# Hybrid mixer, expert layer and two modulated attention blocks for 512 tokens

A Trainium2 kernel in Tile, and a series of changes to it. Each change is traced through the code, then its result is given.

The kernel carries 512 tokens of width 1024 through a recurrent and attention mixer, a product-key expert layer, and two modulated blocks of neighbourhood and sliding-window attention with convolutional feed-forward parts. Projections run on TensorE with operands split into F32R high and low parts; ScalarE does activations and PSUM copies, VectorE most of the arithmetic, and GpSimd and the sync queue the DMAs. The generator `modulation` streams `w_mod` through two `mraw` slots into a single `mod` PSUM slot and is advanced one step at a time by `fill`, so that it runs in between other work. A relative-position bias is computed into `t5ln`, stored to the DRAM tile `t5d`, broadcast into `t5b`, and read back as diagonal windows `wh` by `da_scores`. Tile pools give out the slots, and recorded reads and writes of each tile produce the semaphore waits that order engines and DMAs.

## The inputs

The reference program's inputs, by name, type and shape:

~~~text
x: float32 [1, 512, 1024]
norm1_g: float32 [1, 1024]
w_in: float32 [1, 1024, 3080]
conv_w: float32 [1, 4, 512]
conv_b: float32 [1, 512]
wq_m: float32 [1, 4, 128, 128]
wk_m: float32 [1, 4, 128, 128]
ig_b: float32 [1, 4]
fg_b: float32 [1, 4]
mh_norm_g: float32 [1, 4, 128]
skip_m: float32 [1, 4, 128]
qn_g: float32 [1, 8, 64]
kn_g: float32 [1, 8, 64]
rel_bias: float32 [32, 8]
w_out: float32 [1, 1024, 1024]
norm2_g: float32 [1, 1024]
w_query: float32 [1, 1024, 2048]
sub_keys1: float32 [1, 8, 128, 128]
sub_keys2: float32 [1, 8, 128, 128]
expert_u: float32 [1, 16384, 1024]
expert_v: float32 [1, 16384, 1024]
c_2: float32 [1, 1024]
ctx_2: float32 [1, 256, 1024]
c_ctx_2: float32 [1024]
w_mod_2: float32 [2, 1024, 6144]
b_mod_2: float32 [2, 6144]
g_attn_2: float32 [2, 1024]
g_ffn_2: float32 [2, 1024]
na_w_qkv_2: float32 [1, 1024, 3072]
na_g_q_2: float32 [1, 64]
na_g_k_2: float32 [1, 64]
na_rpb_2: float32 [1, 16, 15, 31]
na_w_o_2: float32 [1, 1024, 1024]
swa_w_qkv_2: float32 [1, 1024, 1536]
swa_g_q_2: float32 [1, 64]
swa_g_k_2: float32 [1, 64]
swa_sink_2: float32 [1, 16]
swa_w_o_2: float32 [1, 1024, 1024]
ga_w_qkv_2: float32 [0, 1024, 1536]
ga_g_q_2: float32 [0, 64]
ga_g_k_2: float32 [0, 64]
ga_w_o_2: float32 [0, 1024, 1024]
ffn_w_up_2: float32 [2, 1024, 5632]
ffn_conv_w_2: float32 [2, 3, 5632]
ffn_conv_b_2: float32 [2, 5632]
ffn_w_down_2: float32 [2, 2816, 1024]
~~~

## The kernel

This version passes the check below. Parts that the changes do not touch are left out, as marked.

~~~python
import math
from contextlib import ExitStack
import numpy as np
import concourse.bass as bass
import concourse.tile as tile
from concourse import mybir
from concourse._compat import with_exitstack
F32 = mybir.dt.float32
F32R = mybir.dt.float32r
BF16 = mybir.dt.bfloat16
U32 = mybir.dt.uint32
AF = mybir.ActivationFunctionType
OP = mybir.AluOpType
AX = mybir.AxisListType
PS = bass.MemoryType.PSUM
DR = bass.MemoryType.DRAM
T = 512
D = 1024
KT = D // 128
NEG = -1.0e30
NA_FIRST = (0, 1, 3, 4)
EPS = 1e-6
def t5_bucket(d):
    n, mx = 32, 2048
    e = n // 2
    nf = np.maximum(d, 1).astype(np.float32)
    large = e + (np.log(nf / np.float32(e)) / np.log(mx / e) * (n - e)).astype(np.int32)
    large = np.minimum(large, n - 1)
    return np.where(d < e, d, large)
def na_layout():
    def tile_(kind, n):
        r = np.repeat(np.arange(8), 16)
        if kind == "b":
            return r, n * 16 + np.tile(np.arange(16), 8)
        r8, w = np.repeat(np.arange(8), 8), np.tile(np.arange(8), 8)
        return np.concatenate([r8, r8]), np.concatenate([n * 16 + 8 + w, (n + 2) * 16 + w])
    seq = [tile_("b", 0), tile_("b", 1), tile_("m", 0), tile_("m", 1), tile_("b", 2), tile_("b", 3)]
    qr, qw = np.repeat(np.arange(8), 16), np.tile(np.arange(16), 8)
# ... lines 39 to 50 left out
def const_arrays():
# ... lines 52 to 80 left out
    tab = np.stack([np.concatenate([cos, cos], 1), np.concatenate([-sin, sin], 1)], 1)
    c["rope"] = np.ascontiguousarray(tab.reshape(4, 128, 2, 64).transpose(1, 0, 2, 3))
    c["iota4"] = np.broadcast_to(np.repeat(np.arange(128), 4).astype(f), (128, 512)).copy()
    c["rank16"] = np.broadcast_to(np.repeat(np.arange(16), 128).astype(f), (128, 2048)).copy()
    return c
@with_exitstack
def body(ctx: ExitStack, tc: tile.TileContext, a: dict, out: bass.AP, dbg=None, stop=None):
    nc = tc.nc
    dbg = dbg or {}
    def dump(name, t):
        if name in dbg:
            for k in range(dbg[name].shape[1]):
                nc.gpsimd.dma_start(dbg[name][:, k], t[:, k])
    ve, se, pe, gp, sy = nc.vector, nc.scalar, nc.tensor, nc.gpsimd, nc.sync
    def pool(stack, name, bufs=1, **kw):
        return stack.enter_context(tc.tile_pool(name=name, bufs=bufs, **kw))
# ... lines 97 to 104 left out
    WB = 4
    def acc(name="acc", n=512):
        return ph["acc"].tile([128, n], F32, name=name, tag="acc")
    def mix(shape, name="mix", tag="mix"):
        return ph[tag].tile(shape, F32, name=name, tag=tag)
    def t2(n=T, name="t2", p=128):
        return tp.tile([p, n], F32, name=name, tag="t2")
    def at(n, name):
        return ph["at"].tile([128, n], F32, name=name, tag="at")
    class Cols:
        def __init__(self, tiles):
            self.tiles = tiles
        def __getitem__(self, ix):
            return self.tiles[ix[1]][(ix[0],) + tuple(ix[2:])]
    def x_tiles(name):
        return Cols([xp.tile([128, T], F32, name=name, tag="X%d" % k) for k in range(KT)])
    def split_tile(tag, kt=KT):
        return hx.tile([128, kt, T], F32R, name="h" + tag, tag="h" + tag)
    def cload(pl, name, shape, dt=F32):
        t = pl.tile(shape, dt, name=name)
        gp.dma_start(t, a[name])
        return t
    cp.tile([128, 8], F32, name="pad")
    sm.tile([128, 24], F32, name="pads", bufs=1)
    ident = cp.tile([128, 128], F32, name="ident")
    gp.memset(ident, 0.0)
    gp.affine_select(ident, ident, [[-1, 128]], OP.not_equal, 1.0, base=0, channel_multiplier=1)
    ones = cp.tile([128, 128], F32, name="ones")
    ve.memset(ones, 1.0)
    def split(src, shape, pl, tag, bufs=None):
        kw = {} if bufs is None else {"bufs": bufs}
        hi = pl.tile(shape, F32R, name=tag + "h", **kw)
        lo = pl.tile(shape, F32R, name=tag + "l", **kw)
        split_into(hi, lo, src)
        return hi, lo
    def split_into(hi, lo, src):
        se.activation(hi, src, AF.Copy)
        ve.tensor_tensor(lo, src, hi.bitcast(F32), OP.subtract)
    def wload(src, shape):
        raw = wp.tile(shape, F32, name="wraw", bufs=3)
        sy.dma_start(raw, src)
        return raw
    def wunit(src):
        return split(wload(src, [128, KT, 128]), [128, KT, 128], wp, "w", WB)
    def mm3(ps, wh, wl, xh, xl):
        n = len(wh)
        for i in range(n):
            pe.matmul(ps, wh[i], xh[i], start=i == 0, stop=False)
            pe.matmul(ps, wh[i], xl[i], start=False, stop=False)
            pe.matmul(ps, wl[i], xh[i], start=False, stop=i == n - 1)
    def proj(ps, w, h, ks=range(KT)):
        (wh, wl), (hh, hl) = w, h
        for k in ks:
            pe.matmul(ps, wh[:, k], hh[:, k], start=k == 0, stop=False)
            pe.matmul(ps, wh[:, k], hl[:, k], start=False, stop=False)
            pe.matmul(ps, wl[:, k], hh[:, k], start=False, stop=k == KT - 1)
    def proj_many(jobs):
        for k in range(KT):
            for ps, w, h in jobs:
                proj(ps, w, h, [k])
    def nat_load(src, n):
        m = 1024 // n
        return [split(wload(src[i], [128, m, n]), [128, m, n], wp, "w", WB) for i in range(KT // m)]
    def nat_many(jobs):
        for k in range(KT):
            for ps, (hh, hl), t, w in jobs:
# ... lines 171 to 173 left out
                for i in range(nt):
                    s = slice((t + i) * 128, (t + i + 1) * 128)
                    for x, y in ((hh, wh), (hl, wh), (hh, wl)):
                        pe.matmul(ps[:, i], x[:, k, s], y, start=k == 0 and i == 0 and x is hh and y is wh,
                                  stop=k == KT - 1 and i == nt - 1 and y is wl)
    def nat_proj(ps, h, t, w):
        nat_many([(ps if len(ps.shape) == 3 else ps.unsqueeze(1), h, t, w)])
    def newton(y, v, t):
        ve.tensor_tensor(t, y, y, OP.mult)
        ve.scalar_tensor_tensor(t, t, -0.5, v, OP.mult, OP.mult)
        ve.scalar_tensor_tensor(y, t, 1.5, y, OP.add, OP.mult)
    def rsqrt(y, v, t):
        se.activation(y, v, AF.Ln)
        se.activation(y, y, AF.Exp, scale=-0.5)
        newton(y, v, t)
    def token_rstd(xt, n):
# ... lines 190 to 202 left out
        v = sm.tile([128, nt], F32, name="nv")
        y = sm.tile([128, nt], F32, name="ny")
        w = sm.tile([128, nt], F32, name="nw")
# ... lines 206 to 208 left out
        for t in range(nt):
            pe.matmul(bc[:, t * 128:(t + 1) * 128], y[:, t:t + 1].to_broadcast([128, 128]), ident,
                      start=True, stop=True)
        return bc
    def norm_split(xt, n, gcol, hh, hl, shift=None, order=None, keep=False):
        with tc.high_priority():
            norm_first(xt, n, gcol, hh, hl, shift, order, keep)
# ... lines 216 to 230 left out
    def pipeline(items, *stages):
        run([(it, stages) for it in items])
# ... lines 233 to 240 left out
    def soft(it):
        n, w = it["n"], it.get("w", it["n"])
        den = [expo(sb, w, nm) for sb, nm in zip(it["sb"], it["nm"])]
        for sb, d in zip(it["sb"], den):
            scale_rows(sb, n, d)
    pin = tc.keep_in_program_order
    def spread(xs, ys):
        out, n = [], 0
        for i, x in enumerate(xs):
            out.append(x)
            while n < len(ys) and n * len(xs) < (i + 1) * len(ys):
                out.append(ys[n])
                n += 1
        return out
    def head_stats(ps3, g):
        sq = t2(g * 64, "hsq").rearrange("p (g c) -> p g c", c=64)
        se.activation(sq, ps3, AF.Square)
        v = sm.tile([128, g], F32, name="hv", bufs=3)
        y = sm.tile([128, g], F32, name="hy", bufs=3)
# ... lines 260 to 264 left out
    def head_apply(out3, ps3, g, v, y):
        w = sm.tile([128, g], F32, name="hw")
        newton(y, v, w)
        ve.tensor_tensor(out3, ps3, y.unsqueeze(2).to_broadcast([128, g, 64]), OP.mult)
    def transpose(ps, src):
        pe.transpose(ps, src, ident[:src.shape[0], :src.shape[0]])
    def expo(sb, w, nm):
        den = sm.tile([128, 1], F32, name="den", bufs=6)
        se.activation(sb[:, :w], sb[:, :w], AF.Exp, scale=-1.0, bias=nm, accum_out=den)
        return den
    def scale_rows(sb, n, den):
        ve.reciprocal(den, den)
        ve.tensor_scalar(sb[:, :n], sb[:, :n], den, None, OP.mult)
# ... lines 278 to 281 left out
    modx = cp.tile([128, 2, 48], F32, name="modx")
    modc = cp.tile([128, 2, 48], F32, name="modc")
    gmx = cp.tile([128, 2, 16], F32, name="gmx")
    gmc = cp.tile([128, 2, 16], F32, name="gmc")
    sc = cp.tile([128, KT, 32], F32, name="silc")
    ve.memset(sc, 0.0)
    cc_ = cload(cp, "ccols", [128, KT, 2])
    se.activation(sc[:, :, 0:2], cc_, AF.Silu)
    def tables(name="natural_log_exp_and_others"):
        tc.keep_in_program_order(se.preload_act_table_set(name))
    tables()
    def modulation(mp_, pmod, ly):
        bm = cload(mp_, "bmod", [128, 2, 48])
        for g in range(3):
            ps = pmod.tile([128, 512], F32, name="mod")
            for k in range(KT):
                for hf in range(2):
                    raw = mp_.tile([128, 4, 256], F32, name="mraw", bufs=2)
                    sy.dma_start(raw, a["w_mod"][ly, g, k, hf])
                    for c in range(4):
                        o = 32 * c
                        pe.matmul(ps[o:o + 32, hf * 256:hf * 256 + 256], sc[:, k], raw[:, c],
                                  start=k == 0 and hf == 0, stop=k == KT - 1 and hf == 1, tile_position=(0, o))
                if k < KT - 1:
                    yield
            rows = mp_.tile([128, 512], F32, name="mrow")
            se.activation(rows, ps, AF.Copy)
            tp = pmod.tile([128, 4, 128], F32, name="mod")
            for b_ in range(4):
# ... lines 311 to 317 left out
        for m_, gm in ((modx, gmx), (modc, gmc)):
            for i in range(2):
                ve.scalar_tensor_tensor(gm[:, ly, i * 8:i * 8 + 8], m_[:, ly, i * 24 + 8:i * 24 + 16], 1.0,
                                        c2[:, ly, i * 8:i * 8 + 8], OP.add, OP.mult)
    def fill(n=1):
        for _ in range(n):
            next(ph["mod"], None)
    b1 = ctx.enter_context(ExitStack())
    ph["acc"] = pool(b1, "pacc", 3, space=PS)
    XT = x_tiles("XT")
    for k in range(KT):
        sy.dma_start(XT[:, k], a["xT"][k * 128:(k + 1) * 128])
    with ExitStack() as mx:
        mp_ = pool(mx, "mod")
        pmod = pool(mx, "pmod", 1, space=PS)
        ho = pool(mx, "mho")
        ml_ = mx.enter_context(ExitStack())
        ph["mod"] = modulation(mp_, pmod, 0)
        hp = pool(ml_, "mh")
        wk = pool(ml_, "mwork", 2)
        ph["mix"] = pool(mx, "pmix", 3, space=PS)
        pl2 = pool(mx, "plong", 1, space=PS)
        def row(name):
            return wk.tile([4, T], F32, name=name, tag="row", bufs=4)
        t5oh = wp.tile([32, 640], F32, name="t5oh", tag="wraw", bufs=3)
        t5ln = wp.tile([8, 640], F32, name="t5ln", tag="wraw", bufs=3)
        relb = sm.tile([32, 8], F32, name="relb", bufs=1)
        gp.dma_start(t5oh, a["t5oh"])
        gp.dma_start(t5ln, a["t5ln"])
        gp.dma_start(relb, a["rel_bias"])
        t5d = dp.tile([8, 640], F32, name="t5d")
        for i in range(2):
            ps = mix([8, 320], "t5")
            pe.matmul(ps, relb, t5oh[:, i * 320:(i + 1) * 320], start=True, stop=True)
            ve.tensor_tensor(t5ln[:, i * 320:(i + 1) * 320], ps, t5ln[:, i * 320:(i + 1) * 320], OP.add)
        gp.dma_start(t5d, t5ln)
        t5b = dp.tile([8, 128, 640], F32, name="t5b")
        fill(2)
        hh, hl = split_tile("h"), split_tile("l")
        norm_split(XT, T, cols[:, 0:8], hh, hl)
        h = (hh, hl)
        g4 = cload(hp, "gbias", [36, 1])
        sel4 = cload(hp, "sel4", [4, 4, 128])
        col4 = cload(hp, "col4", [128, 4, 4])
        cmT = cload(hp, "cmaskT", [128, 128])
        wqk = cload(hp, "wqk_m", [128, 8, 128])
        zrow = hp.tile([4, 128], F32, name="zrow")
# ... lines 365 to 380 left out
        b = hp.tile([4, T], F32, name="bcum")
# ... lines 382 to 384 left out
        rw = hp.tile([36, T], F32, name="rw")
# ... lines 386 to 388 left out
        cm = hp.tile([4, T], F32, name="cmx")
# ... lines 390 to 395 left out
        wx = row("wx")
        ve.tensor_tensor(v4(wx), v4(r), cl.to_broadcast([4, 4, 128]), OP.subtract)
        se.activation(rw[32:36], wx, AF.Exp)
        ml = sm.tile([4, 4], F32, name="ml", bufs=1)
        blc = sm.tile([4, 4], F32, name="blc", bufs=1)
        ve.tensor_copy(blc, bl.rearrange("p n o -> p (n o)"))
        ve.tensor_tensor(ml, blc, cl.rearrange("p n o -> p (n o)"), OP.add)
        mp = sm.tile([4, 5], F32, name="mp", bufs=1)
        ve.memset(mp, 0.0)
        ve.tensor_tensor_scan(mp[:, 1:5], blc, ml, 0.0, OP.add, OP.max)
        ab = sm.tile([4, 8], F32, name="ab", bufs=1)
# ... lines 407 to 410 left out
        abd = sm.tile([4, 4, 8], F32, name="abd", bufs=1)
# ... lines 412 to 415 left out
        abc = hp.tile([128, 4, 8], F32, name="abc")
        ve.tensor_copy(abc.rearrange("p h n -> p (h n)"), aps)
        mpb = mp[:, 0:4].unsqueeze(2).to_broadcast([4, 4, 128])
        M = cm
        ve.tensor_tensor(v4(M), v4(cm), mpb, OP.max)
        iw = hp.tile([4, T], F32, name="iw")
# ... lines 422 to 426 left out
        rwc = hp.tile([128, 4, 36], F32, name="rwc")
# ... lines 428 to 431 left out
        cT = hp.tile([128, 4, T], F32, name="cT")
# ... lines 433 to 446 left out
        vE = hp.tile([128, 4, 4, 129], F32, name="vE")
        ve.memset(vE[:, :, :, 128:129], 1.0)
        w = nat_load(a["w_nat"][0], 512)
        for t in range(4):
            ps = acc()
            nat_proj(ps, h, t, w)
            se.activation(vE[:, t, :, 0:128], ps.rearrange("p (h c) -> p h c", h=4), AF.Copy)
        pin(sy.dma_start(t5b, t5d.unsqueeze(1).to_broadcast([8, 128, 640])))
        KS = 128 ** -0.5
        qkm = x_tiles("qkm")
        qmT, kmT = Cols(qkm.tiles[0:4]), Cols(qkm.tiles[4:8])
        for hd in range(4):
            ps = mix([128, T])
            pe.matmul(ps, wqk[:, hd], cT[:, hd], start=True, stop=True)
            se.activation(qmT[:, hd], ps, AF.Copy)
            ps = mix([128, T])
            pe.matmul(ps, wqk[:, 4 + hd], cT[:, hd], start=True, stop=True)
            se.activation(kmT[:, hd], ps, AF.Copy, scale=KS)
        CE = hp.tile([128, 3, 4, 129], F32, name="CE")
        for n in range(3):
            if n:
                fill()
            kp = mix([128, 4, 128], "kp")
            for hd in range(4):
                pe.matmul(kp[:, hd], cT[:, hd, n * 128:(n + 1) * 128], wqk[:, 4 + hd], start=True, stop=True)
            kn = wk.tile([128, 4, 128], F32, name="kn")
            ve.scalar_tensor_tensor(kn, kp, KS, rwc[:, n, 32:36].unsqueeze(2).to_broadcast([128, 4, 128]),
                                    OP.mult, OP.mult)
            for hd in range(4):
# ... lines 476 to 484 left out
        lps = pl2.tile([36, T], F32, name="den", tag="long")
        dps, sps = lps[0:4], lps[32:36]
        for hd in range(4):
            fill()
            mb = mix([128, T], "mb")
            pe.matmul(mb, sel4[:, hd], M, start=True, stop=True)
            E = t2(T, "E")
# ... lines 492 to 497 left out
            QS = t2(T, "QS")
# ... lines 499 to 503 left out
            SD = t2(T, "SD")
# ... lines 505 to 513 left out
            se.activation(q, nu, AF.Square)
            pe.matmul(sps, col4[:, hd], q, start=hd == 0, stop=hd == 3, tile_position=(0, 32))
            pe.matmul(dps, col4[:, hd], SD, start=hd == 0, stop=False)
            for n in range(1, 4):
                s = slice(n * 128, (n + 1) * 128)
                nz = sm.tile([128, 4], F32, name="nz", bufs=4)
                ve.tensor_scalar(nz, col4[:, hd], CE[:, n - 1, hd, 128:129], None, OP.mult)
                pe.matmul(dps[:, s], nz, QS[:, s], start=False, stop=hd == 3 and n == 3)
        dd = row("dd")
        ve.scalar_tensor_tensor(dd, dps, -1.0, em, OP.mult, OP.max)
# ... lines 524 to 533 left out
        ymh = ho.tile([128, 4, T], F32R, name="ymh")
        yml = ho.tile([128, 4, T], F32R, name="yml")
        qT = ho.tile([128, 4, T], F32, name="qT")
        kT = ho.tile([128, 4, T], F32, name="kT")
        vN = ho.tile([128, 4, T], F32, name="vN")
        gq = hp.tile([128, 4], F32, name="gq")
# ... lines 540 to 542 left out
        def qk_proj(it):
            if it["t"] == 0:
                wn[it["ci"]] = nat_load(a["w_nat"][it["ci"]], 512)
            it["ps"] = acc()
            nat_proj(it["ps"], h, it["t"], wn[it["ci"]])
            it["vy"] = head_stats(views(it["ps"]), 8)
        def qk_out(it):
# ... lines 550 to 554 left out
            ve.tensor_tensor(it["dst"][:, :, it["t"] * 128:(it["t"] + 1) * 128], pt,
                             it["g"].unsqueeze(2).to_broadcast([128, 4, 128]), OP.mult)
        pipeline([dict(dst=dst, ci=ci, g=gc, t=t) for dst, ci, gc in ((qT, 1, gq), (kT, 2, cols[:, 52:56]))
                  for t in range(4)], qk_proj, qk_out)
# ... lines 559 to 579 left out
        def da_scores(it):
            j, i = it["j"], it["i"]
            n = it["n"] = 128 * (i + 1)
            if i == 3:
                it["hd"]["wh"] = [whp.tile([128, T], F32, name="wh") for _ in range(2)]
                for e, wh in enumerate(it["hd"]["wh"]):
                    gp.dma_start(wh, bass.AP(tensor=t5b.tensor, offset=t5b.offset + (2 * j + e) * 128 * 640 + 127,
                                             ap=[[639, 128], [1, T]]))
            fill()
            it["st"] = st = [acc("s", n) for _ in range(2)]
            for e in range(2):
# ... lines 591 to 593 left out
            for e in range(2):
                sb = at(n, "sb")
                nm = sm.tile([128, 1], F32, name="nm", bufs=6)
# ... lines 597 to 599 left out
        def da_turn(it):
            n = it["n"]
            for sb in it["sb"]:
                pt = mix([128, n], "pt")
                for k in range(n // 128):
                    transpose(pt[:, k * 128:(k + 1) * 128], sb[:, k * 128:(k + 1) * 128])
                se.activation(sb, pt, AF.Copy)
        def da_out(it):
            j, i, hd = it["j"], it["i"], it["hd"]
            if i == 3:
                hd["ya"] = pl2.tile([128, T], F32, name="ya", tag="long")
# ... lines 611 to 621 left out
        XT = x_tiles("XT")
        for k in range(KT):
            sy.dma_start(XT[:, k], a["xT"][k * 128:(k + 1) * 128])
        y = ([ymh[:, k] for k in range(4)] + [yah[:, k] for k in range(4)],
             [yml[:, k] for k in range(4)] + [yal[:, k] for k in range(4)])
        for j in range(KT):
# ... lines 628 to 630 left out
            ve.tensor_tensor(XT[:, j], XT[:, j], ps, OP.add)
        fill(25)
    dump("xmix", XT)
    if stop == "mix":
        return
    NE, NGR, TG = 128, 4, 32
    with ExitStack() as ex:
# ... lines 638 to 642 left out
        xdr1 = dp.tile([KT, 128, T], F32, name="xdr1")
        for k in range(KT):
            sy.dma_start(xdr1[k], XT[:, k])
        norm_split(XT, T, cols[:, 8:16], hh, hl, keep=True)
        hf = XT
        ND, TS = T - 128, T // 128 - 1
        LEAD, RB = 8, 5
        gep = pool(ex, "gelu", LEAD)
        rp = pool(ex, "rows")
        rows = rp.tile([128, RB, D], F32, name="rows")
        kp = pool(pp, "keys")
        gdr = dp.tile([ND // TG, 128, NE, TG], F32, name="gdr")
        gT = kp.tile([128, T], F32, name="gT")
        eT = kp.tile([128, 2, T], BF16, name="eT")
        gt0 = ep.tile([128, ND // TG, NGR, TG], F32, name="gt")
        sgate = ep.tile([128, 128], F32, name="sgate")
        spre = ep.tile([128, 128], F32, name="spre")
        sidx = ep.tile([128, 128], U32, name="sidx")
        rank16 = cload(kp, "rank16", [128, 2048], BF16)
        r16 = rank16.rearrange("p (a h) -> p a h", a=16)
        ib16 = kp.tile([128, 4, 16, 16], BF16, name="ib16")
        ic = kp.tile([128, 4, 8, 16], U32, name="ic")
# ... lines 665 to 667 left out
        SP = [LEAD + 1 + i * 11 // 2 for i in range(20)]
        gedr = dp.tile([len(SP), 128, ND], F32, name="gedr")
        def early_products(es):
            for e in es:
                raw = wload(a["expert_u"][e], [128, KT, 128])
                ps = acc(n=ND)
                for k in range(KT):
                    pe.matmul(ps, raw[:, k], hf[:, k, :ND], start=k == 0, stop=k == KT - 1)
                    if k < KT - 1:
                        yield
                t = gep.tile([128, ND], F32, name="ge") if e < LEAD else t2(ND, "gs")
# ... lines 679 to 681 left out
                else:
                    gp.dma_start(gedr[SP.index(e)], t)
                yield
        early = early_products(list(range(LEAD)) + SP)
        def ahead(n):
            for _ in range(n):
                next(early, None)
        with ExitStack() as gx:
            mp_ = pool(gx, "mod")
            kp_ = pool(gx, "topk")
            ph["mod"] = modulation(mp_, pmod, 1)
            v16 = kp_.tile([128, 4, 16, 16], F32, name="v16")
            i16 = kp_.tile([128, 4, 16, 16], U32, name="i16")
            vc = kp_.tile([128, 4, 8, 16], F32, name="vc")
            def top16(vals, idx, src, n, tag):
                ve.max(vals[:, 0:8], src)
                ve.max_index(idx[:, 0:8], vals[:, 0:8], src)
                rest = kp_.tile([128, n], F32, name="rest" + tag, bufs=2)
                ve.match_replace(rest, vals[:, 0:8], src, -3.4e38)
                ve.max(vals[:, 8:16], rest)
                ve.max_index(idx[:, 8:16], vals[:, 8:16], rest)
            for hd in range(8):
                for half in range(2):
                    u = hd * 2 + half
                    keys = kp_.tile([128, 128], F32, name="keys", bufs=2)
                    gp.dma_start(keys, a["keys"][u])
                    ps = acc()
                    proj(ps, wunit(a["w_query"][u]), h)
                    fill(1 + half)
                    ahead(4)
                    q = t2(name="pq")
                    se.activation(q, ps, AF.Copy)
                    st = mix([128, 4, 128], "sc")
                    for t in range(4):
                        pe.matmul(st[:, t], q[:, t * 128:(t + 1) * 128], keys, start=True, stop=True)
                    for t in range(4):
                        top16(v16[:, t, u], i16[:, t, u], st[:, t], 128, "k")
                for t in range(4):
                    cand = kp_.tile([128, 112], F32, name="cand", bufs=2)
                    for c0, i0, i1, nj in ((0, 0, 4, 16), (64, 4, 16, 4)):
                        gp.tensor_tensor(cand[:, c0:c0 + (i1 - i0) * nj].rearrange("p (a b) -> p a b", b=nj),
                                         v16[:, t, 2 * hd, i0:i1].unsqueeze(2).to_broadcast([128, i1 - i0, nj]),
                                         v16[:, t, 2 * hd + 1, 0:nj].unsqueeze(1).to_broadcast([128, i1 - i0, nj]), OP.add)
                    top16(vc[:, t, hd], ic[:, t, hd], cand, 112, "c")
            for t in range(4):
                ve.tensor_tensor(vc[:, t, :, 1:], vc[:, t, :, 1:], vc[:, t, :, 0:1].to_broadcast([128, 8, 15]),
                                 OP.subtract)
                ve.memset(vc[:, t, :, 0:1], 0.0)
            gate = kp_.tile([128, 4, 8, 16], F32, name="gate")
            se.activation(gate, vc, AF.Exp)
            gs = sm.tile([128, 4, 8], F32, name="gs", bufs=1)
            ve.tensor_reduce(gs, gate, AX.X, OP.add)
            ve.reciprocal(gs, gs)
            for t in range(4):
                ve.tensor_tensor(gate[:, t], gate[:, t], gs[:, t].unsqueeze(2).to_broadcast([128, 8, 16]), OP.mult)
            for t in range(4):
                if t == TS:
# ... lines 739 to 744 left out
            htok = rp.tile([128, D], F32, name="tok")
            for i in range(2):
                tps = mix([128, 4, 128], "htp")
                for k in range(4):
                    transpose(tps[:, k], hf[:, i * 4 + k, ND:])
                se.activation(htok[:, i * 512:i * 512 + 512], tps.rearrange("p k n -> p (k n)"), AF.Copy)
            fill(25)
        with ExitStack() as gx:
            gk = pool(gx, "ghot")
            gst_ = [rows[:, :4].rearrange("p r n -> p (r n)"),
                    pool(gx, "gstage").tile([128, NE * TG], F32, name="gst")]
            iota4 = cload(gk, "iota4", [128, 512], BF16)
            i4 = iota4.rearrange("p (e t) -> p e t", t=4)
            def pair_keys(t, eng):
                tps = mix([128, 2, 128], "ktp") if t != TS else None
                icf = ic[:, t].rearrange("p h k -> p (h k)")
                cu = gk.tile([128, 128], U32, name="cu", bufs=2)
                cf = gk.tile([128, 128], F32, name="cf", bufs=1)
# ... lines 763 to 766 left out
                for half in range(2):
                    cu = gk.tile([128, 128], U32, name="cu", bufs=2)
# ... lines 769 to 772 left out
                    cb = gk.tile([128, 128], BF16, name="cb", bufs=2)
                    ve.tensor_copy(cb, cu)
                    eq = gk.tile([128, 16, 128], BF16, name="eq", bufs=1)
                    ve.tensor_tensor(eq, r16, cb.unsqueeze(1).to_broadcast([128, 16, 128]), OP.is_equal)
                    ib = ib16[:, t].rearrange("p (h f) a -> p f a h", f=2)[:, half]
                    eng.tensor_tensor(eq.rearrange("p a (h k) -> p a h k", h=8), eq.rearrange("p a (h k) -> p a h k", h=8),
# ... lines 779 to 782 left out
                    if t == TS:
                        if half == 0:
                            e1 = gk.tile([128, 128], F32, name="e1", bufs=1)
                            ve.tensor_tensor(e1, eq[:, 0], eq[:, 1], OP.add)
                        else:
                            e2 = gk.tile([128, 128], F32, name="ei", bufs=1)
# ... lines 789 to 792 left out
                    ei = gk.tile([128, 128], F32, name="ei", bufs=1)
# ... lines 794 to 799 left out
            def g_hot(it):
                tok = it["tok"]
                it["eb"] = eb = gk.tile([128, 2, 128, 4], BF16, name="eb", bufs=2)
# ... lines 803 to 807 left out
            def g_wide(it):
                eb = it["eb"]
                it["o2"] = gk.tile([128, 4, 128], F32, name="o2", bufs=3)
                se.activation(it["o2"], eb[:, 1].rearrange("p e t -> p t e"), AF.Copy)
                it["o1"] = gk.tile([128, 4, 128], F32, name="o1", bufs=3)
                (ve if it["q"] % 3 == 2 or it["q"] < 12 and it["q"] % 2 else gp).tensor_tensor(it["o1"], eb[:, 0].rearrange("p e t -> p t e"),
                                 gT[:, it["tok"]].unsqueeze(2).to_broadcast([128, 4, 128]), OP.mult)
            def g_sum(it):
                it["ps"] = mix([128, 4, 128], "gps")
                for ti in range(4):
                    pe.matmul(it["ps"][:, ti], it["o2"][:, ti], it["o1"][:, ti], start=True, stop=True)
                ahead(1 + (it["q"] % 4 == 3))
# ... lines 820 to 840 left out
        NT = ND // 128
        sums = [[pv.tile([128, 512], F32, name="pv%d%d" % (t, hf)) for hf in range(2)] for t in range(NT)]
        gts = [gt0, vp.tile([128, ND // TG, NGR, TG], F32, name="gt1")]
        def sparse():
            def row(src, k):
                r = rows[:, k % RB]
                gp.indirect_dma_start(r, None, src, bass.IndirectOffsetOnAxis(ap=sidx[:, k:k + 1], axis=0))
                return r
# ... lines 849 to 854 left out
            o = rp.tile([128, D], F32, name="tok")
# ... lines 856 to 865 left out
        def u_raw(e):
            if e < NE and e not in SP:
                uw[e] = wload(a["expert_u"][e], [128, KT, 128])
        def v_raw(e):
            if e < NE:
                raw = vp.tile([128, D], F32, name="vraw", bufs=2)
                sy.dma_start(raw, a["expert_v"][e])
                vw[e] = raw
        def gates(grp):
            if 0 < grp < NE // NGR:
                gp.dma_start(gts[grp % 2], gdr[:, :, grp * NGR:(grp + 1) * NGR].rearrange("g p e t -> p g e t"))
        def prepare(eu, ev, rows_=2):
# ... lines 878 to 882 left out
            if eu in uw:
                raw = uw.pop(eu)
                wh, wl = [wp.tile([128, KT, 128], F32R, name=n, bufs=WB) for n in ("wh", "wl")]
# ... lines 886 to 891 left out
            if ev < NE:
                raw = vw.pop(ev)
                ah, al = [vp.tile([128, ND], F32R, name=n, bufs=2) for n in ("ah", "al")]
                vh, vl = [vp.tile([128, D], F32R, name=n, bufs=3) for n in ("vh", "vl")]
# ... lines 896 to 905 left out
        def u_product(e):
            if e < NE:
                ge[e] = t = gep.tile([128, ND], F32, name="ge")
# ... lines 909 to 929 left out
        XT = x_tiles("XT")
# ... lines 931 to 962 left out
    C = 256
    CT = pool(ctx, "ctxres").tile([128, KT, C], F32, name="CT")
    for k in range(KT):
        sy.dma_start(CT[:, k], a["ctxT"][k * 128:(k + 1) * 128])
    def normed_x(ly, i, order=None):
        h = (split_tile("h"), split_tile("l"))
        norm_split(XT, T, gmx[:, ly, i * 8:i * 8 + 8], *h, modx[:, ly, i * 24:i * 24 + 8], order)
        return h
    def normed_c(pl, ly, i):
        hc = pl.tile([128, 2, KT, C], F32R, name="hc")
        hc = (hc[:, 0], hc[:, 1])
        norm_split(CT, C, gmc[:, ly, i * 8:i * 8 + 8], *hc, modc[:, ly, i * 24:i * 24 + 8])
        return hc
    def out_early(w, ox, begun, ks, n=3):
        for j in range(n):
            begun[j] = (wunit(w[j]), acc())
            for k in ks:
                proj(begun[j][1], begun[j][0], ox, [k])
                yield
# ... lines 982 to 994 left out
    def conv_ffn(ly, ctx_too):
        with ExitStack() as fx:
# ... lines 997 to 1004 left out
            NG, NJ = 2, 22
            parts = [(h, T, "fx", XT, modx)] + ([(hc, C, "fc", CT, modc)] if ctx_too else [])
            def conv(ps, n, j, name):
                y = ft.tile([128, n], F32, name=name, tag="ft")
                ve.tensor_scalar(y, ps, cv[:, 1, j:j + 1], cv[:, 3, j:j + 1], OP.mult, OP.add)
                ve.scalar_tensor_tensor(y[:, 1:], ps[:, :n - 1], cv[:, 0, j:j + 1], y[:, 1:], OP.mult, OP.add)
                ve.scalar_tensor_tensor(y[:, :n - 1], ps[:, 1:], cv[:, 2, j:j + 1], y[:, :n - 1], OP.mult, OP.add)
                return y
            def gate(ps, n, j):
                y = conv(ps, n, 22 + j, "cg")
                se.activation(y, y, AF.Silu)
                return y
            def gated(ps, n, j, g, tag):
                y = conv(ps, n, j, "ca")
                ve.tensor_tensor(y, y, g, OP.mult)
                return split(y, [128, n], fw, tag, 4)
# ... lines 1021 to 1062 left out
    def to_blocks(ap):
        return ap.rearrange("p (r c w) -> p c r w", c=4, w=16)
    def of_blocks(ap):
        return ap.rearrange("p (c r w) -> p c r w", c=4, w=16)
    tables()
    with ExitStack() as la:
# ... lines 1069 to 1078 left out
        xdr = dp.tile([KT, 128, T], F32, name="xdr")
        oTc = np_.tile([128, KT, C], F32, name="oTc")
        nmask = cload(np_, "na_mask", [128, 4, 256])
        v64 = lambda ap: ap.rearrange("p (g c) -> p g c", c=64)
        def na_proj(it):
            na_begin(it)
            nat_many([it["job"]])
            na_end(it)
        def na_begin(it):
            kind, tt, c, w = it["kind"], it["tt"], it["c"], it["s"]["w"]
            if kind not in w:
                w[kind] = nat_load(a["na_qkv"][kind * 4 + c], 256)
            it["ps"] = acc().rearrange("p (t n) -> p t n", t=2)
            it["job"] = (it["ps"], h, tt * 2, w[kind]) if tt < 2 else (it["ps"], hc, 0, w[kind])
# ... lines 1093 to 1106 left out
        def na_apply(it):
            if it["kind"] < 2:
                it["qn"] = qn = t2(name="qn")
                head_apply(v64(qn), it["ps"].rearrange("p t (g c) -> p (t g) c", c=64), 8, *it["vy"])
# ... lines 1111 to 1132 left out
        def at_scores(it):
# ... lines 1134 to 1137 left out
            if it["lat"]:
                h0 = 4 * it["c"] + 2 * p
                it["bias"] = bias = nw.tile([128, 2, 256], F32, name="bias", bufs=2)
# ... lines 1141 to 1153 left out
            for e in range(2):
                nm = sm.tile([128, 2], F32, name="nm2", bufs=6)
# ... lines 1156 to 1165 left out
        def at_turn(it):
            n = it["n"]
            for sb in it["sb"]:
                pt = mix([128, n], "pt", "pt")
                for k in range(n // 128):
                    transpose(pt[:, k * 128:(k + 1) * 128], sb[:, k * 128:(k + 1) * 128])
                se.activation(sb, pt, AF.Copy)
# ... lines 1173 to 1190 left out
        def na_state():
            return dict(qT=nw.tile([128, 2, T], F32, name="qT"), kT=nw.tile([128, 2, 6, 128], F32, name="kT"),
                        qTc=nw.tile([128, 2, C], F32, name="qTc"), kTc=nw.tile([128, 2, C], F32, name="kTc"),
                        vb=nw.tile([128, 6, 256], F32, name="vb"), vc=nw.tile([128, 2, 256], F32, name="vc"),
                        vdr=dp.tile([4, 8, 16, 256], F32, name="vdr", bufs=2), w={})
        s_ = na_state()
        h = normed_x(0, 0, (to_blocks, of_blocks))
        for k in range(KT):
            sy.dma_start(xdr[k], XT[:, k])
        oT = x_tiles("oT")
        first = [dict(kind=kind, tt=2, c=0, s=s_) for kind in (2, 1)]
# ... lines 1202 to 1214 left out
        def early():
            for j in range(6):
                split_into(ox[0][:, j], ox[1][:, j], oT[:, j])
            yield from out_early(a["na_o"], ox, begun, range(6))
# ... lines 1219 to 1230 left out
        oc = np_.tile([128, 2, KT, C], F32R, name="oc", tag="hc")
# ... lines 1232 to 1236 left out
        XT = x_tiles("XT")
        for k in range(KT):
            sy.dma_start(XT[:, k], xdr[k])
        out_proj(a["na_o"], ox, oc, 0, begun, 6)
    dump("xna", XT)
# ... lines 1242 to 1249 left out
    with ExitStack() as la:
# ... lines 1251 to 1258 left out
        rope = t2(T, "rope").rearrange("p (t u c) -> p t u c", u=2, c=64)
        gp.dma_start(rope, a["rope"])
        gswa = cload(np_, "gswa", [128, 2, 2, 64])
        ve.tensor_scalar(gswa[:, 0], gswa[:, 0], 64 ** -0.5, None, OP.mult)
        sink = cload(np_, "sink", [128, 16])
        nsink = np_.tile([128, 16], F32, name="nsink")
        ve.tensor_scalar(nsink, sink, -1.0, None, OP.mult)
        rt_ = np_.tile([128, 2, 4, 2, 64], F32, name="ropeg")
# ... lines 1267 to 1273 left out
        kT = np_.tile([128, 2, 4, T], F32R, name="kTx")
        kTc = np_.tile([128, 2, 4, C], F32R, name="kTcx")
        vx = np_.tile([128, 4, 256], F32, name="vx")
        vcx = np_.tile([128, 2, 256], F32, name="vcx")
        def rotated(out, qn, i, t0):
            for ti in range(2):
# ... lines 1280 to 1282 left out
                for u in range(2):
                    s, d = slice(32 - 32 * u, 64 - 32 * u), slice(32 * u, 32 * u + 32)
                    gp.tensor_tensor(r_[:, :, d], x[:, :, s], tab[:, 1, d].unsqueeze(1).to_broadcast([128, 4, 32]), OP.mult)
                ve.tensor_tensor(x, x, tab[:, 0].unsqueeze(1).to_broadcast([128, 4, 64]), OP.mult)
                ve.tensor_tensor(o, x, r_, OP.add)
        def qkv(ci, tt, bank):
            ps = ph[bank].tile([128, T], F32, name=bank, tag=bank).rearrange("p (t n) -> p t n", t=2)
            return ps, (ps, h, tt * 2, wcur[ci]) if tt < 2 else (ps, hc, 0, wcur[ci])
        def qnorm(it):
            qn = t2(name="qn")
            head_apply(qn.rearrange("p (g c) -> p g c", c=64), it["ps"].rearrange("p t (g c) -> p (t g) c", c=64), 8, *it["vy"])
            return qn.rearrange("p (t g c) -> p t g c", t=2, c=64)
        wcur = {ci: nat_load(a["swa_qkv"][ci], 256) for ci in (4, 5)}
        def kv_end(it):
            tt, ps = it["tt"], it["ps"]
            if it["ci"] == 4:
                it["vy"] = head_stats(ps.rearrange("p t (g c) -> p (t g) c", c=64), 8)
            else:
                se.activation(vx[:, tt * 2:tt * 2 + 2] if tt < 2 else vcx, ps, AF.Copy)
        def k_turn(it):
# ... lines 1303 to 1307 left out
            else:
                for ti in range(2):
                    ve.tensor_tensor(kd[ti][:, :, 0], qn[:, ti], gswa[:, 1, 0].unsqueeze(1).to_broadcast([128, 4, 64]),
                                     OP.mult)
            for ti in range(2):
# ... lines 1313 to 1320 left out
        for it in kv:
            it["ps"], it["job"] = qkv(it["ci"], it["tt"], "acc" if it["ci"] == 4 and it["tt"] != 1 else "mix")
            if it["tt"] == 2:
                nat_many([it["job"]])
            elif it["tt"] == 1 and it["ci"] == 5:
                nat_many([x["job"] for x in kv[:4]])
                for x in kv[:4]:
# ... lines 1328 to 1333 left out
        oT = np_.tile([128, KT, T], F32, name="oT", tag="hc")
        def q_proj(it):
            c, tt = it["c"], it["tt"]
            if c not in wcur:
                wcur[c] = nat_load(a["swa_qkv"][c], 256)
            it["ps"], job = qkv(c, tt, "acc" if c else "mix")
            nat_many([job])
            it["vy"] = head_stats(it["ps"].rearrange("p t (g c) -> p (t g) c", c=64), 8)
        def q_rot(it):
            it["qr"] = qr = t2(name="qr")
            q4 = qr.rearrange("p (t g c) -> p t g c", t=2, c=64)
            rotated([q4[:, 0], q4[:, 1]], qnorm(it), 0, it["tt"] * 2)
# ... lines 1346 to 1356 left out
        def window(i):
            return max(0, i - 1) * 128, min(4, i + 2) * 128
        def sw_scores(it):
# ... lines 1360 to 1375 left out
            for e in range(2):
                hd = 4 * c + 2 * p + e
                sb = ph["at"].tile([128, 641], F32, name="sb", tag="at")
                nm = sm.tile([128, 2], F32, name="nm2", bufs=6)
# ... lines 1380 to 1387 left out
                it["w"] = n + C + 1
                gp.tensor_copy(sb[:, n + C:n + C + 1], nsink[:, hd:hd + 1])
                it["sb"].append(sb)
                it["nm"].append(nm)
# ... lines 1392 to 1417 left out
        def q_items(c):
            s_ = dict(qT=nw.tile([128, 2, 2, T], F32R, name="qT"))
            return s_, [(dict(c=c, tt=tt, s=s_), (q_proj, q_rot, q_turn)) for tt in range(2)]
# ... lines 1421 to 1423 left out
        def early():
            for j in range(6):
                split_into(ox[0][:, j], ox[1][:, j], oT[:, j])
            yield from out_early(a["swa_o"], ox, begun, range(6), 1)
# ... lines 1428 to 1446 left out
    for k in range(KT):
        sy.dma_start(out[k * 128:(k + 1) * 128], XT[:, k])
def units(w):
    k, n = w.shape
    return np.ascontiguousarray(w.reshape(k // 128, 128, n // 128, 128).transpose(2, 1, 0, 3)).reshape(n // 128, 128, k)
def chunks(w, n):
    k, m = w.shape
    a = 1024 // n
    return np.ascontiguousarray(w.reshape(k // 128 // a, a, 128, m // n, n).transpose(3, 0, 2, 1, 4))
def colv(v):
    return np.ascontiguousarray(np.asarray(v).reshape(-1, 128).T)
def layout(i):
    f = np.float32
# ... lines 1460 to 1466 left out
    g[:, :4], g[:, 32:] = ig, fg
    o["w_gate"] = np.ascontiguousarray(g.reshape(KT, 128, 36).transpose(1, 0, 2))
    gb = np.zeros((36, 1), f)
    gb[:4, 0], gb[32:, 0] = i["ig_b"][0], i["fg_b"][0]
# ... lines 1471 to 1476 left out
    c[:, 40:44], c[:, 44:48] = i["mh_norm_g"][0].T, i["skip_m"][0].T
    c[:, 48:52], c[:, 52:56] = colv(i["qn_g"][0].reshape(-1)), colv(i["kn_g"][0].reshape(-1))
    o["cols1"] = c
    o["wqk_m"] = np.ascontiguousarray(np.concatenate([i["wq_m"][0], i["wk_m"][0]]).transpose(1, 0, 2))
    o["w_out"] = units(i["w_out"][0])
    o["w_query"] = units(i["w_query"][0])
    ks = np.stack([i["sub_keys1"][0], i["sub_keys2"][0]], 1).reshape(16, 128, 128)
    o["keys"] = np.ascontiguousarray(ks.transpose(0, 2, 1))
    o["expert_u"] = np.ascontiguousarray(
        i["expert_u"][0].reshape(128, 128, KT, 128).transpose(0, 3, 2, 1)).reshape(128, 128, D)
    o["expert_u_rows"] = np.ascontiguousarray(i["expert_u"][0])
    o["expert_v"] = np.ascontiguousarray(i["expert_v"][0]).reshape(128, 128, D)
    g = np.zeros((128, 2, 16), f)
    for l in range(2):
        g[:, l, :8], g[:, l, 8:] = colv(i["g_attn_2"][l]), colv(i["g_ffn_2"][l])
    o["cols2"] = g
    o["gqk2"] = np.stack([np.tile(i[n][0], 2) for n in ("na_g_q_2", "na_g_k_2")], 1)
    gs = np.stack([i["swa_g_q_2"][0], i["swa_g_k_2"][0]])
    gs = np.stack([gs, np.concatenate([gs[:, 32:], gs[:, :32]], 1)], 1)
    o["gswa"] = np.ascontiguousarray(np.broadcast_to(gs, (128, 2, 2, 64)))
    o["ccols"] = np.ascontiguousarray(np.stack([colv(i["c_2"][0]), colv(i["c_ctx_2"])], 2))
    o["bmod"] = np.ascontiguousarray(np.stack([colv(i["b_mod_2"][l]) for l in range(2)], 1))
    o["w_mod"] = np.ascontiguousarray(
        i["w_mod_2"].reshape(2, KT, 128, 3, 4, 2, 256).transpose(0, 3, 1, 5, 2, 4, 6)).reshape(2, 3, KT, 2, 128, 1024)
    o["ctxT"] = np.ascontiguousarray(i["ctx_2"][0].T)
    o["na_qkv"] = chunks(i["na_w_qkv_2"][0], 256)
    o["na_o"] = units(i["na_w_o_2"][0])
    dr, dc, _ = na_layout()
    o["na_bias"] = np.ascontiguousarray(i["na_rpb_2"][0][:, dr, dc])
    o["swa_qkv"] = chunks(i["swa_w_qkv_2"][0], 256)
    o["swa_o"] = units(i["swa_w_o_2"][0])
    o["sink"] = np.ascontiguousarray(np.broadcast_to(i["swa_sink_2"][0], (128, 16)))
    o["ffn_up"] = np.stack([units(i["ffn_w_up_2"][l]) for l in range(2)])
    o["ffn_down"] = np.ascontiguousarray(i["ffn_w_down_2"].reshape(2, 22, 128, D))
    cv = np.concatenate([i["ffn_conv_w_2"], i["ffn_conv_b_2"][:, None]], 1)
    for l in range(2):
        o["ffn_conv%d" % l] = np.ascontiguousarray(cv[l].reshape(4, 44, 128).transpose(2, 0, 1))
    o["rel_bias"] = np.ascontiguousarray(i["rel_bias"])
    return o
def kernel(**inputs):
# ... lines 1517 to 1521 left out
    for name, v in lay.items():
        arrays[f"in_{name}_dram"] = v
        args[name] = nc.dram_tensor(f"in_{name}_dram", v.shape, mybir.dt.from_np(v.dtype), kind="ExternalInput").ap()
    out = nc.dram_tensor("out_0_dram", (D, T), F32, kind="ExternalOutput").ap()
# ... lines 1526 to 1531 left out
~~~

## The check

Each version is built for the chip and then run in the instruction-level simulator with its race detector on. The run must end, and the outputs must be finite and agree with the reference within bounds. A version can fail by a data race (a PSUM bank conflict among them), a semaphore race, a deadlock, NaN or inf, wrong values, a read of memory that it has not written, or a refusal by the build. The simulator fills memory that was never written with NaN and refuses most reads of bytes that still belong to an earlier tile. Tile gives a tile its slot at its first write; tiles of one tag take their slots in the order in which the code first writes them, while other ready work may be reordered; a deadlock over slots is found when the kernel is built.

## Change 1, to the kernel above

~~~diff
--- before.py
+++ after.py
@@ -296,12 +296,12 @@
             ps = pmod.tile([128, 512], F32, name="mod")
             for k in range(KT):
                 for hf in range(2):
-                    raw = mp_.tile([128, 4, 256], F32, name="mraw", bufs=2)
+                    raw = mp_.tile([128, 2, 512], F32, name="mraw", bufs=2)
                     sy.dma_start(raw, a["w_mod"][ly, g, k, hf])
-                    for c in range(4):
-                        o = 32 * c
-                        pe.matmul(ps[o:o + 32, hf * 256:hf * 256 + 256], sc[:, k], raw[:, c],
-                                  start=k == 0 and hf == 0, stop=k == KT - 1 and hf == 1, tile_position=(0, o))
+                    for c in range(2):
+                        o = 32 * (hf * 2 + c)
+                        pe.matmul(ps[o:o + 32], sc[:, k], raw[:, c], start=k == 0, stop=k == KT - 1,
+                                  tile_position=(0, o))
                 if k < KT - 1:
                     yield
             rows = mp_.tile([128, 512], F32, name="mrow")
@@ -352,7 +352,8 @@
             ve.tensor_tensor(t5ln[:, i * 320:(i + 1) * 320], ps, t5ln[:, i * 320:(i + 1) * 320], OP.add)
         gp.dma_start(t5d, t5ln)
         t5b = dp.tile([8, 128, 640], F32, name="t5b")
-        fill(2)
+        gp.dma_start(t5b, t5d.unsqueeze(1).to_broadcast([8, 128, 640]))
+        fill(4)
         hh, hl = split_tile("h"), split_tile("l")
         norm_split(XT, T, cols[:, 0:8], hh, hl)
         h = (hh, hl)
@@ -451,7 +452,6 @@
             ps = acc()
             nat_proj(ps, h, t, w)
             se.activation(vE[:, t, :, 0:128], ps.rearrange("p (h c) -> p h c", h=4), AF.Copy)
-        pin(sy.dma_start(t5b, t5d.unsqueeze(1).to_broadcast([8, 128, 640])))
         KS = 128 ** -0.5
         qkm = x_tiles("qkm")
         qmT, kmT = Cols(qkm.tiles[0:4]), Cols(qkm.tiles[4:8])
@@ -464,8 +464,6 @@
             se.activation(kmT[:, hd], ps, AF.Copy, scale=KS)
         CE = hp.tile([128, 3, 4, 129], F32, name="CE")
         for n in range(3):
-            if n:
-                fill()
             kp = mix([128, 4, 128], "kp")
             for hd in range(4):
                 pe.matmul(kp[:, hd], cT[:, hd, n * 128:(n + 1) * 128], wqk[:, 4 + hd], start=True, stop=True)
@@ -1497,7 +1495,7 @@
     o["ccols"] = np.ascontiguousarray(np.stack([colv(i["c_2"][0]), colv(i["c_ctx_2"])], 2))
     o["bmod"] = np.ascontiguousarray(np.stack([colv(i["b_mod_2"][l]) for l in range(2)], 1))
     o["w_mod"] = np.ascontiguousarray(
-        i["w_mod_2"].reshape(2, KT, 128, 3, 4, 2, 256).transpose(0, 3, 1, 5, 2, 4, 6)).reshape(2, 3, KT, 2, 128, 1024)
+        i["w_mod_2"].reshape(2, KT, 128, 3, 2, 1024).transpose(0, 3, 1, 4, 2, 5))
     o["ctxT"] = np.ascontiguousarray(i["ctx_2"][0].T)
     o["na_qkv"] = chunks(i["na_w_qkv_2"][0], 256)
     o["na_o"] = units(i["na_w_o_2"][0])
~~~

The change makes each `w_mod` matmul fill 512 columns of one 32-partition block, relays `w_mod` on the host to suit, issues the `t5b` broadcast earlier from GpSimd, and redistributes `fill` calls. Two things are to be checked: whether block `32 * (hf * 2 + c)` of `ps` receives the weight columns its readers expect, and whether `t5b` is completely written from a finished `t5d` before `wh` loads it.

The host reshape `(2, KT, 128, 3, 2, 1024)` with `transpose(0, 3, 1, 4, 2, 5)` puts column `g * 2048 + hf * 1024 + m` at position m of `a["w_mod"][ly, g, k, hf]`. `raw` is `[128, 2, 512]`, so `raw[:, c]` starts at column 512 * (2hf + c) of the group, and `o = 32 * (hf * 2 + c)` sends it to block b = 2hf + c. Block b receives columns 512b to 512b + 511. The replaced loop put column c * 512 + hf * 256 + j in block c, which is the same layout. The Trainium skill's PSUM page confines a starting matmul's clear to the bank and quadrants it writes, so the four blocks accumulate independently.

`gp.dma_start(t5d, t5ln)` follows both 320-column adds into `t5ln`. The broadcast reads `t5d`, so it waits for that DMA's completion, and it writes all 8 × 128 × 640 elements. The later `wh` load names `t5b.tensor` and waits for the broadcast; its index 127 + 639p + q ends at 81,791 of a head's 81,920. The moved `fill` calls shift only when steps run: the `mod` and `mraw` tiles are made inside the one generator, in its own order, and `fill(25)` at the end of the `mx` block covers its 21 printed yields.

Verdict: it passes the check.

Result: the version passed the check.

## Change 2, to the kernel above

~~~diff
--- before.py
+++ after.py
@@ -352,7 +352,8 @@
             ve.tensor_tensor(t5ln[:, i * 320:(i + 1) * 320], ps, t5ln[:, i * 320:(i + 1) * 320], OP.add)
         gp.dma_start(t5d, t5ln)
         t5b = dp.tile([8, 128, 640], F32, name="t5b")
-        fill(2)
+        gp.dma_start(t5b, t5d.unsqueeze(1).to_broadcast([8, 128, 640]))
+        fill(4)
         hh, hl = split_tile("h"), split_tile("l")
         norm_split(XT, T, cols[:, 0:8], hh, hl)
         h = (hh, hl)
~~~

The change adds a GpSimd DMA that broadcasts `t5d` into `t5b` ahead of the first norm, keeps the later pinned one, and raises `fill(2)` to `fill(4)`. Two things are to be checked: whether both writes of `t5b` are ordered after `t5d`, with each other and before the `wh` loads, and whether the `modulation` steps issued earlier find slots for `mod` and `mraw`.

`gp.dma_start(t5d, t5ln)` writes `t5d`; the new GpSimd DMA and the pinned sync DMA both read it and both write all 8 × 128 × 640 elements of `t5b`. The Trainium skill's DMA page says that only a completion semaphore orders a DMA behind an earlier one. The recorded accesses supply those waits: each broadcast after the write of `t5d`, the sync broadcast after the GpSimd one on `t5b`, and each `wh` load, through `t5b.tensor`, after both. The pinned sync DMA stands later in the code, and the new one waits only for `t5d`, so no circle arises. Both broadcasts store the same values.

`fill(4)` runs k = 0 to 3 of g = 0. That makes eight `raw` tiles on two `mraw` slots, each freed by its four matmuls, which besides that tile need only `sc`, written at the top, and `ps`. The `tp` tile that shares the tag `mod` comes after k = 7, so one `ps` holds the single slot throughout these steps. Later `fill` calls resume at k = 4, and surplus ones return `None`.

Verdict: it passes the check.

Result: the version passed the check.

## Change 3, to the kernel above

~~~diff
--- before.py
+++ after.py
@@ -464,8 +464,6 @@
             se.activation(kmT[:, hd], ps, AF.Copy, scale=KS)
         CE = hp.tile([128, 3, 4, 129], F32, name="CE")
         for n in range(3):
-            if n:
-                fill()
             kp = mix([128, 4, 128], "kp")
             for hd in range(4):
                 pe.matmul(kp[:, hd], cT[:, hd, n * 128:(n + 1) * 128], wqk[:, 4 + hd], start=True, stop=True)
~~~

The change removes the `fill()` calls from the loop over `n` that computes `kp` and `kn`, so that `modulation` advances two steps fewer there. Two things are to be checked: whether the remaining `fill` calls run the `modulation` generator to its end before `ph["mod"]` is replaced, and whether the first writes of `mod` and `mraw` still come in an order their slots allow.

The line `if k < KT - 1:` lets `modulation` yield seven times for each of three g, 21 printed yields. The printed calls that remain are `fill(2)`, one `fill()` for each of four heads, one in every `da_scores`, and `fill(25)` as the last statement of the `mx` block, where the pools `mod` and `pmod` are still open. That last call alone exceeds the 22 steps those yields make, and `next(ph["mod"], None)` makes surplus calls harmless. `ph["mod"] = modulation(mp_, pmod, 1)` stands after that block, so the first generator has ended by then.

Every `mod` and `mraw` tile of this block is made inside the one generator, so its first writes keep the generator's order whichever `fill` advances it. In each g, `ps` takes the single `mod` slot, `rows` copies it, and `tp` follows. Each `raw` waits for the four matmuls on the tile two before it, and those need only `sc`, `raw` and `ps`. `kp` and `kn` use other tags, so no slot wait leads back to them.

Verdict: it passes the check.

Result: the version passed the check.

## Change 4, to the kernel above

~~~diff
--- before.py
+++ after.py
@@ -451,7 +451,6 @@
             ps = acc()
             nat_proj(ps, h, t, w)
             se.activation(vE[:, t, :, 0:128], ps.rearrange("p (h c) -> p h c", h=4), AF.Copy)
-        pin(sy.dma_start(t5b, t5d.unsqueeze(1).to_broadcast([8, 128, 640])))
         KS = 128 ** -0.5
         qkm = x_tiles("qkm")
         qmT, kmT = Cols(qkm.tiles[0:4]), Cols(qkm.tiles[4:8])
~~~

The change removes the pinned sync-queue DMA that broadcasts `t5d` into `t5b` after the `vE` loop. Two things are to be checked: whether the DMAs left on the sync queue are correctly ordered with no pinned instruction at that point, and whether every element of `t5b` that the `wh` loads in `da_scores` read has been written by then.

The sync queue still carries the `wload` DMAs of `nat_load`, the `mraw` loads that `fill` issues, and later the reload of `XT`. Each writes its own tile, and the readers of that tile wait for its full completion count. The Trainium skill's DMA page says that completion on a hardware-generated queue is not in issue order, so none of those waits could rest on the place of the removed instruction. The first place holds.

`t5b = dp.tile([8, 128, 640], F32, name="t5b")` only names the tile. The removed statement was the copy that filled it; the bias still reaches `t5d` through `gp.dma_start(t5d, t5ln)` and stops there. At `i == 3`, `da_scores` loads `wh` from `tensor=t5b.tensor`, with row p and column q at 127 + 639p + q inside the head's 81,920 elements. All 128 rows of 512 lie in memory that nothing has filled, which the simulator holds as NaN.

The whole source of the first `wh` load is therefore NaN. A chip would instead read whatever bytes that DRAM held, which is wrong as well.

Verdict: it produces NaN or inf.

Result: the version produced NaN or inf.

~~~text
NonfiniteError: t5b_155 has 65536 nan elements, 100%
~~~

## Change 5, on top of change 1

~~~diff
--- before.py
+++ after.py
@@ -1495,7 +1495,7 @@
     o["ccols"] = np.ascontiguousarray(np.stack([colv(i["c_2"][0]), colv(i["c_ctx_2"])], 2))
     o["bmod"] = np.ascontiguousarray(np.stack([colv(i["b_mod_2"][l]) for l in range(2)], 1))
     o["w_mod"] = np.ascontiguousarray(
-        i["w_mod_2"].reshape(2, KT, 128, 3, 2, 1024).transpose(0, 3, 1, 4, 2, 5))
+        i["w_mod_2"].reshape(2, KT, 128, 3, 4, 2, 256).transpose(0, 3, 1, 5, 2, 4, 6)).reshape(2, 3, KT, 2, 128, 1024)
     o["ctxT"] = np.ascontiguousarray(i["ctx_2"][0].T)
     o["na_qkv"] = chunks(i["na_w_qkv_2"][0], 256)
     o["na_o"] = units(i["na_w_o_2"][0])
~~~

The change sets the host-side construction of `w_mod` to a seven-axis transpose with 256-column pieces, while `modulation` keeps its `[128, 2, 512]` tiles. Two things are to be checked: whether `raw[:, c]` holds 512 consecutive weight columns of the block that `ps[o:o + 32]` stands for, and whether `a["w_mod"][ly, g, k, hf]` has the shape that the DMA into `raw` expects.

The new expression splits a group's 2048 columns as (4, 2, 256) and stores, for each `hf`, the four 256-column pieces that start at 512i + 256hf, for i = 0 to 3. `raw` is `[128, 2, 512]`, so `raw[:, c]` takes pieces i = 2c and 2c + 1, which are not neighbours. Block b = 2hf + c, at `o = 32 * (hf * 2 + c)`, stands for columns 512b to 512b + 511 in the version it starts from. Block 0 now receives 0–255 and 512–767, block 1 receives 1024–1279 and 1536–1791, block 2 receives 256–511 and 768–1023, and block 3 receives 1280–1535 and 1792–2047. Only the first half of block 0 and the second half of block 3 are right.

The final `.reshape(2, 3, KT, 2, 128, 1024)` leaves `[128, 1024]` under `[ly, g, k, hf]`, and 2 × 512 is also 1024 per partition. The DMA is accepted, every byte is written and nothing stops the run. `rows` copies the misplaced columns, the modulation vectors belong to other channels, and the output values are wrong.

Verdict: it gives wrong values.

Result: the version gave wrong values.

~~~text
output 0 (1, 512, 1024): relative error 1.079e+00 (under 2e-2 is asked for); farthest at (0, 193, 610): 97.94004821777344 for -133.01019287109375
~~~
